# A change to a kernel

A Trainium2 kernel in Tile for eight cores. Each change is traced through the code before it is run; then its result is given, and at the end why.

## The inputs

From the reference program:

~~~python
D_MODEL = 2048
BATCH = 1
SEQ = 256
DEPTH = 2
N_MIXERS = 2
PLE_DIM = 256
CONV_K = 31
FFN_CONV_K = 3
D_FF = 5632
DIFF_HEAD_DIM = 128
DIFF_HEADS = D_MODEL // (2 * DIFF_HEAD_DIM)
Q_BLOCK = 128
N_CONV_LAYERS = (DEPTH + 1) // 2
N_ATTN_LAYERS = DEPTH // 2
RMS_EPS = 1e-6
LN_EPS = 1e-5
MASK_VALUE = -1e30
kernel_name = "hybrid_conformer_conv_diff_attn_convffn"
_drawn_inputs = setup_float32
def setup_float32(seed: int = 0) -> dict:
    key = jax.random.key(0)
    ks = jax.random.split(key, 32)
    D, F, dh = D_MODEL, D_FF, DIFF_HEAD_DIM
    na, nb = N_CONV_LAYERS, N_ATTN_LAYERS
    nrm = lambda k, shape, s: jax.random.normal(k, shape, jnp.float32) * s
    gain = lambda k, shape: 1.0 + 0.05 * jax.random.normal(k, shape, jnp.float32)
    return {
        "x": nrm(ks[0], (BATCH, SEQ, D), 1.0),
        "p": nrm(ks[1], (DEPTH, BATCH, SEQ, PLE_DIM), 1.0),
        "pre_mix_g": gain(ks[2], (DEPTH, D)),
        "post_mix_g": gain(ks[3], (DEPTH, D)),
        "conv_w_pw1": nrm(ks[4], (na, D, 2 * D), D ** -0.5),
        "conv_b_pw1": nrm(ks[5], (na, 2 * D), 0.02),
        "conv_w_dw": nrm(ks[6], (na, CONV_K, D), CONV_K ** -0.5),
        "conv_b_dw": nrm(ks[7], (na, D), 0.02),
        "conv_ln_g": gain(ks[8], (na, D)),
        "conv_ln_b": nrm(ks[9], (na, D), 0.02),
        "conv_w_pw2": nrm(ks[10], (na, D, D), D ** -0.5),
        "conv_b_pw2": nrm(ks[11], (na, D), 0.02),
        "attn_w_qkv": nrm(ks[12], (nb, D, 3 * D), D ** -0.5),
        "attn_lambda_q1": nrm(ks[13], (nb, dh), 0.1),
        "attn_lambda_k1": nrm(ks[14], (nb, dh), 0.1),
        "attn_lambda_q2": nrm(ks[15], (nb, dh), 0.1),
        "attn_lambda_k2": nrm(ks[16], (nb, dh), 0.1),
        "attn_subln_g": gain(ks[17], (nb, 2 * dh)),
        "attn_w_o": nrm(ks[18], (nb, D, D), D ** -0.5),
        "pre_ffn_g": gain(ks[19], (DEPTH, D)),
        "post_ffn_g": gain(ks[20], (DEPTH, D)),
        "ffn_w_in": nrm(ks[21], (DEPTH, D, 2 * F), D ** -0.5),
        "ffn_w_dw": nrm(ks[22], (DEPTH, FFN_CONV_K, 2 * F), FFN_CONV_K ** -0.5),
        "ffn_w_out": nrm(ks[23], (DEPTH, F, D), F ** -0.5),
        "ple_pre_g": gain(ks[24], (DEPTH, D)),
        "ple_w_gate": nrm(ks[25], (DEPTH, D, D), D ** -0.5),
        "ple_b_gate": nrm(ks[26], (DEPTH, D), 0.02),
        "ple_w_proj": nrm(ks[27], (DEPTH, PLE_DIM, D), PLE_DIM ** -0.5),
        "ple_post_g": gain(ks[28], (DEPTH, D)),
    }
def setup_float32(seed=0):
    import zlib
    import numpy as np
    out = dict(_drawn_inputs(seed))
    spreads = {}
    factors = {'attn_lambda_q1': 64.0,
     'attn_lambda_k1': 54.752,
     'attn_subln_g': 2.691,
     'ple_pre_g': 4.48,
     'ple_b_gate': 24.143,
     'attn_lambda_q2': 6.281,
     'attn_lambda_k2': 6.853}
    for name, (base, spread) in spreads.items():
        noise = np.random.default_rng([zlib.crc32(name.encode()), seed]).standard_normal(out[name].shape)
        drawn = base * np.exp(spread * noise) if base else spread * noise
        out[name] = __import__('jax').numpy.asarray(drawn.astype(out[name].dtype))
    for name, factor in factors.items():
        out[name] = (out[name] * factor).astype(out[name].dtype)
    return out
def setup_inputs():
    return {k: jnp.asarray(v).astype(jnp.bfloat16) for k, v in setup_float32(0).items()}
~~~

## The kernel

This version passes the check below. Parts that the changes do not touch are left out, as marked.

~~~python
import math
from concourse import mybir
import concourse.bass as bass
G = [list(range(8))]
X8 = ("core_a", "core_b", "hbm")
AF = mybir.ActivationFunctionType
OP = mybir.AluOpType
AX = mybir.AxisListType
BF = mybir.dt.bfloat16
FP = mybir.dt.float32
EPS = 1e-6
LN_EPS = 1e-5
KC = 16
LAMBDA_INIT = 0.8 - 0.6 * math.exp(-0.3 * 1)
def input_shard_spec():
    return {
# ... lines 17 to 21 left out
        "attn_w_o": (None, X8, None),
        "ffn_w_out": (None, X8, None),
        "ple_w_gate": (None, None, X8),
# ... lines 25 to 27 left out
def kernel(tc, ins, outs):
# ... lines 29 to 32 left out
    from contextlib import ExitStack
    with ExitStack() as es:
        const = es.enter_context(tc.sbuf_pool(name="const", bufs=1))
        w4 = es.enter_context(tc.sbuf_pool(name="w4", bufs=17))
        w5 = es.enter_context(tc.sbuf_pool(name="w5", bufs=11))
        gat = es.enter_context(tc.sbuf_pool(name="gat", bufs=2))
        wk = es.enter_context(tc.sbuf_pool(name="wk", bufs=2))
        sm = es.enter_context(tc.sbuf_pool(name="sm", bufs=2))
        ps_acc = es.enter_context(tc.psum_pool(name="psacc", bufs=4))
# ... lines 42 to 47 stand in the diff
        xv = ins["x"][0].rearrange("(a b) d -> a b d", a=2)
        for hf in range(2):
            nc.sync.dma_start(out=xrow[hf * 16:(hf + 1) * 16, :], in_=xv[hf, bass.ds(pid_s * 16, 16), :])
        garow = [const.tile([96, 128], BF, name=f"garow{i}") for i in range(2)]
        gnames = ["pre_mix_g", "post_mix_g", "pre_ffn_g", "post_ffn_g", "ple_pre_g", "ple_post_g"]
        for i, n in enumerate(gnames):
            nc.scalar.dma_start(out=garow[i // 3][(i % 3) * 32:(i % 3) * 32 + 32, :],
                                in_=ins[n].rearrange("l (c p) -> (l c) p", p=128))
        lrow = const.tile([16, 128], BF, name="lrow")
        bp = ins["conv_b_pw1"]
        r2 = lambda ap: ap.rearrange("l (j p) -> (l j) p", p=128)
        nc.scalar.dma_start(out=lrow[0:2, :], in_=r2(bp[:, bass.ds(pid_a * 256, 256)]))
        nc.scalar.dma_start(out=lrow[2:4, :], in_=r2(bp[:, bass.ds(pid_a * 256 + 2048, 256)]))
        nc.gpsimd.dma_start(out=lrow[4:6, :], in_=r2(ins["conv_b_dw"]))
        nc.gpsimd.dma_start(out=lrow[6:8, :], in_=r2(ins["conv_ln_g"]))
        nc.gpsimd.dma_start(out=lrow[8:10, :], in_=r2(ins["conv_ln_b"]))
        nc.gpsimd.dma_start(out=lrow[10:14, :], in_=r2(ins["ple_b_gate"]))
        nc.gpsimd.dma_start(out=lrow[14:16, :], in_=r2(ins["attn_subln_g"]))
        b2row = const.tile([16, 128], BF, name="b2row")
        nc.gpsimd.dma_start(out=b2row[:], in_=ins["conv_b_pw2"].rearrange("l (c p) -> (l c) p", p=128))
        dwrow = set2[0:31, 1408:1664]
        nc.scalar.dma_start(out=dwrow, in_=ins["conv_w_dw"][0])
        fdrow = set2[0:6, 0:1408]
        fdv = ins["ffn_w_dw"].rearrange("l k f -> (l k) f")
        nc.scalar.dma_start(out=fdrow[:, 0:704], in_=fdv[:, bass.ds(pid_a * 704, 704)])
        nc.scalar.dma_start(out=fdrow[:, 704:768], in_=fdv[:, bass.ds(pid_a * 704 + 5632 + 640, 64)])
        nc.scalar.dma_start(out=fdrow[:, 768:1408], in_=fdv[:, bass.ds(pid_a * 704 + 5632, 640)])
        prow = set1[:, 0:1024].rearrange("p (a b) -> p a b", a=4)
        nc.scalar.dma_start(out=prow, in_=ins["p"].rearrange("l b (h t) d -> t (l b h) d", t=128))
        lamrow = set1[:, 1024:1536].rearrange("p (a b) -> p a b", a=4)
        for i, n in enumerate(["attn_lambda_q1", "attn_lambda_k1", "attn_lambda_q2", "attn_lambda_k2"]):
            nc.gpsimd.dma_start(out=lamrow[:, i, :], in_=ins[n][0].partition_broadcast(128))
        hist = []
        def wload(out, in_, pace=True):
# ... lines 82 to 88 left out
            hist.append(i)
        def cols(name, l, off, width, stepper=256):
            kper = 2048 // width
            ts = []
            src = ins[name][l].rearrange("(k p) f -> p k f", p=128)
            for u in range(KC // kper):
                t = w4.tile([128, kper, width], BF, tag="w4", name=f"{name}{l}_{off}_{u}")
                sl = src[:, u * kper:(u + 1) * kper, :]
                if stepper:
                    sl = sl[:, :, bass.ds(pid_s * stepper + off, width)]
                wload(t[:], sl)
                ts.append(t)
            return lambda k, a, b: ts[k // kper][:, k % kper, a:b]
        def rows(name, l, starts):
            ts = []
            for s in starts:
                t = w4.tile([128, 2048], BF, tag="w4", name=f"{name}{l}_{s}")
                wload(t[:], ins[name][l, s:s + 128, :])
                ts.append(t)
            return ts
        def load_win(l):
            ts = []
            src = ins["ffn_w_in"][l].rearrange("(k p) f -> p k f", p=128)
            for u in range(8):
                t = w5.tile([128, 2, 1408], BF, tag="w5", name=f"win{l}_{u}")
                for d, so, n in ((0, 0, 704), (704, 5632 + 640, 64), (768, 5632, 640)):
                    wload(t[:, :, d:d + n], src[:, 2 * u:2 * u + 2, bass.ds(pid_s * 704 + so, n)], pace=(n > 64))
                ts.append(t)
            return ts
        WOUT = [0, 128, 256, 384, 512, 576]
        pw1_src = ins["conv_w_pw1"][0].rearrange("(k p) f -> p k f", p=128)
        pw1 = []
        for u in range(4):
            t = w4.tile([128, 4, 512], BF, tag="w4", name=f"pw1_{u}")
            for h in range(2):
                wload(t[:, :, h * 256:(h + 1) * 256],
                      pw1_src[:, 4 * u:4 * u + 4, bass.ds(pid_s * 256 + h * 2048, 256)])
            pw1.append(t)
        wproj = const.tile([128, 2, 2, 256], BF, name="wproj")
# ... lines 128 to 148 stand in the diff
        nc.vector.memset(onesLN[:], 1.0 / (2048 * 16))
# ... lines 150 to 172 stand in the diff
            nc.scalar.activation(e, e, AF.Exp, scale=-1.0)
        def sig_mul(out, e, x):
            recip1p(e)
            nc.vector.tensor_mul(out, x, e)
        hst = [const.tile([128, KC, 16], FP, name=f"hst{i}") for i in range(2)]
        def bc_t(ap):
# ... lines 179 to 212 stand in the diff
        def reduce_tokens(hf, psb, bias=None):
            src = wk.tile([128, 2048], BF, tag="a2a_s", name="a2a_s")
            for n in range(4):
                if n % 2:
                    nc.vector.tensor_copy(src[:, n * 512:(n + 1) * 512], psb[n][:])
                else:
                    nc.scalar.activation(src[:, n * 512:(n + 1) * 512], psb[n][:], AF.Copy)
            rx = wk.tile([128, 2048], BF, tag="a2a_r", name="a2a_r")
            with tc.collective(replica_groups=G, shared_outs=[rx[:]], sems=1) as cc:
# ... lines 222 to 227 stand in the diff
                mm(y[:, c, :], rx[:, c * 128:(c + 1) * 128], msum[:])
            if bias is None:
                return y
            yb = sm.tile([128, KC, 16], FP, tag="yb", name="yb")
# ... lines 232 to 255 stand in the diff
        wq = cols("attn_w_qkv", 0, 0, 256)
        wkk = cols("attn_w_qkv", 0, 2048, 256)
        wv = cols("attn_w_qkv", 0, 4096, 256)
        wo = rows("attn_w_o", 0, [0, 128])
# ... lines 260 to 302 stand in the diff
        nc.vector.memset(z[:, :, 0:2], 0.0)
        def hk(g, k):
            return g[:, :, k, :]
# ... lines 306 to 311 stand in the diff
                th = wk.tile([128, 128], FP, tag="t5", bufs=8, name="th")
                a2 = wk.tile([128, 128], FP, tag="t5", bufs=8, name="a2")
                nc.scalar.activation(th[:], ps[:, 2 + j, :], AF.Exp, bias=lvh[:, BG + j:BG + j + 1], scale=-1.0)
# ... lines 315 to 330 stand in the diff
            ss = wk.tile([16, 256], FP, tag="t1k", bufs=4, name="ss")
            nc.vector.tensor_copy(ss[:], st[0:16, 0:256])
            sr = wk.tile([128, 256], FP, tag="t1k", bufs=4, name="sr")
            with tc.collective(replica_groups=G, shared_outs=[sr[:]], sems=1) as cc:
                inc = cc.remote_dma_broadcast_einops(sr[:], ss[:], remote_sem=cc.sems[0], repeat="R p f -> S (R p) f")
                cc.wait_inc(cc.sems[0], inc, acquire=[sr[:]])
# ... lines 337 to 342 stand in the diff
            m = wk.tile([128, 3, 128], FP, tag="lnm", name="lnm")
            nc.vector.tensor_copy(m[:, 0, :], mu)
            nc.vector.tensor_mul(m[:, 1, :], m[:, 0, :], m[:, 0, :])
            nc.vector.tensor_sub(m[:, 2, :], st[:, 128:256], m[:, 1, :])
            nc.vector.tensor_scalar_max(m[:, 2, :], m[:, 2, :], 0.0)
            nc.scalar.activation(m[:, 2, :], m[:, 2, :], AF.Ln, bias=epsc[:, 1:2])
            nc.scalar.activation(m[:, 2, :], m[:, 2, :], AF.Exp, scale=-0.5)
            v = wk.tile([128, 2, 128], FP, tag="t1k", bufs=4, name="lnv")
            nc.vector.tensor_sub(v[:], u[:, 0, :, :], m[:, 0:1, :].to_broadcast([128, 2, 128]))
            nc.vector.tensor_mul(v[:], v[:], m[:, 2:3, :].to_broadcast([128, 2, 128]))
            s = wk.tile([128, 2, 128], BF, tag="t5", bufs=8, name="lns")
            for j in range(2):
                nc.scalar.activation(v[:, j, :], v[:, j, :], AF.Identity, bias=lv[:, LNB + j:LNB + j + 1], scale=lv[:, LNG + j:LNG + j + 1])
# ... lines 356 to 366 stand in the diff
        for hf in range(2):
            nc.vector.memset(act[hf][0:64, 5, :], 0.0)
        GROUPS = [[0, 5, 1, 6], [2, 7, 3, 8], [4, 9, 10]]
        def ffn(l, hf):
            g = hT[hf]
# ... lines 372 to 377 stand in the diff
                            lhs = w[:, k % 2, ct * 128:(ct + 1) * 128]
                        elif ct < 10:
                            lhs = w[:, k % 2, 768 + (ct - 5) * 128:768 + (ct - 4) * 128]
                        else:
                            lhs = w[:, k % 2, 640:768]
                        mm(ps[:, i, :], lhs, hk(g, k), start=(k == 0), stop=(k == KC - 1))
                n = len(grp)
                zo = gi * 4
                nc.scalar.activation(z[:, zo:zo + n, 2 + hf * 128:2 + (hf + 1) * 128], ps[:, 0:n, :], AF.Copy)
                acc = wk.tile([128, 4, 128], FP, tag="t2k", bufs=3, name="facc")
                for i, ct in enumerate(grp):
                    zz = z[:, zo + i, :]
                    o = hf * 128
                    wv3 = fdc[:, ct, l * 3:l * 3 + 3]
                    nc.vector.tensor_scalar_mul(acc[:, i, :], zz[:, o:o + 128], wv3[:, 0:1])
                    nc.vector.scalar_tensor_tensor(acc[:, i, :], zz[:, o + 1:o + 129], wv3[:, 1:2], acc[:, i, :], OP.mult, OP.add)
                    nc.vector.scalar_tensor_tensor(acc[:, i, :], zz[:, o + 2:o + 130], wv3[:, 2:3], acc[:, i, :], OP.mult, OP.add)
                sg = wk.tile([128, 2, 128], FP, tag="t1k", bufs=4, name="sg")
                if gi < 2:
                    nc.scalar.activation(sg[:], acc[:, 0::2, :], AF.Exp, scale=-1.0)
                    nc.vector.tensor_mul(acc[:, 1::2, :], acc[:, 0::2, :], acc[:, 1::2, :])
                    sig_mul(act[hf][:, 2 * gi:2 * gi + 2, :], sg[:], acc[:, 1::2, :])
                else:
                    sh = wk.tile([128, 128], FP, tag="t5", bufs=8, name="sh")
                    nc.scalar.activation(sg[:, 0, :], acc[:, 0, :], AF.Exp, scale=-1.0)
                    nc.scalar.activation(sg[64:128, 1, :], acc[0:64, 2, :], AF.Exp, scale=-1.0)
                    nc.scalar.activation(sh[64:128, :], acc[0:64, 2, :], AF.Copy)
                    nc.vector.tensor_mul(acc[:, 1, :], acc[:, 0, :], acc[:, 1, :])
# ... lines 406 to 415 stand in the diff
            for j in range(2):
                th = wk.tile([128, 128], FP, tag="t5", bufs=8, name="th")
                nc.scalar.activation(th[:], ps[:, j, :], AF.Exp, bias=lvh[:, BGATE + 2 * l + j:BGATE + 2 * l + j + 1], scale=-1.0)
                recip1p(th[:])
                nc.vector.tensor_mul(src[:, :, j, :], projh[:, l, j, hf * 128:(hf + 1) * 128].rearrange("p (s t) -> p s t", t=16),
                                        th[:].rearrange("p (s t) -> p s t", t=16))
            rx = wk.tile([128, 8, 32], BF, tag="t5", bufs=8, name="pl_r")
            with tc.collective(replica_groups=G, shared_outs=[rx[:]], sems=1) as cc:
                inc = cc.remote_dma_broadcast_einops(rx[:], src[:].rearrange("p s j t -> p s (j t)"), remote_sem=cc.sems[0],
                                                     rearrange="R p S f -> S p R f")
                cc.wait_inc(cc.sems[0], inc, acquire=[rx[:]])
            return rx[:].rearrange("p r (j t) -> p (r j) t", t=16)
        qT = const.tile([128, 2, 256], BF, name="qT")
        kT = const.tile([128, 2, 256], BF, name="kT")
        vt = const.tile([128, 2, 256], BF, name="vt")
        scale = 128 ** -0.5
        def qkv(hf):
# ... lines 433 to 438 stand in the diff
            nc.vector.tensor_copy(qT[:, :, sl], ps[:, 0:2, :])
            nc.scalar.activation(kT[:, :, sl], ps[:, 2:4, :], AF.Copy)
# ... lines 441 to 450 stand in the diff
        def attend(hf):
# ... lines 452 to 457 stand in the diff
            nc.vector.tensor_add(s[:, :, 0:kw], ps[:, :, 0:kw], mask[:, None, 256 - kw:256].to_broadcast([128, 2, kw]))
            mx = wk.tile([128, 2], FP, tag="mx", name="mx")
            nc.vector.tensor_reduce(out=mx[:], in_=s[:, :, 0:kw], axis=AX.X, op=OP.max)
            nc.vector.tensor_scalar_mul(mx[:], mx[:], -scale)
            sm_ = wk.tile([128, 2], FP, tag="smx", name="smx")
            for c in range(2):
                nc.scalar.activation(s[:, c, 0:kw], s[:, c, 0:kw], AF.Exp, bias=mx[:, c:c + 1], scale=scale, accum_out=sm_[:, c:c + 1])
            rc = wk.tile([128, 2], FP, tag="rc", name="rc")
            nc.vector.reciprocal(rc[:], sm_[:])
            nc.vector.tensor_mul(rc[:], rc[:], lams[:, 0:2])
# ... lines 468 to 484 stand in the diff
            r = wk.tile([128, 128], FP, tag="t5", bufs=8, name="orstd")
            nc.scalar.activation(r[:], st[:, 0:128], AF.Ln, bias=lams[:, 3:4])
            nc.scalar.activation(r[:], r[:], AF.Exp, scale=-0.5)
# ... lines 488 to 515 stand in the diff
                for i in range(4):
                    mm(ps[0:16, i * 128:(i + 1) * 128], ho[:, n * 4 + i, :], ident[:])
                if n % 2:
                    nc.vector.tensor_copy(ob[:, n * 512:(n + 1) * 512], ps[0:16, :])
                else:
                    nc.scalar.activation(ob[:, n * 512:(n + 1) * 512], ps[0:16, :], AF.Copy)
            rx = wk.tile([128, 2048], BF, tag="a2a_r", name="a2a_f")
            with tc.collective(replica_groups=G, shared_outs=[rx[:]], sems=1) as cc:
# ... lines 524 to 541 stand in the diff
~~~

## The check

Each version is built for the chip and then run in the instruction-level simulator with its race detector on. The run must end, and the outputs must be finite and agree with the reference within bounds. A version can fail by a data race, a semaphore race, a deadlock, NaN or inf, wrong values, a read of memory that it has not written, or a refusal by the build. The simulator fills memory that was never written with NaN and refuses most reads of bytes that still belong to an earlier tile. Tile gives a tile its slot at its first write; tiles of one tag take their slots in the order in which the code first writes them, while other ready work may be reordered; a deadlock over slots is found when the kernel is built.

## Change 1, to the kernel above

~~~diff
--- before.py
+++ after.py
@@ -42,6 +42,15 @@
         ps_mm = es.enter_context(tc.psum_pool(name="psmm", bufs=2))
         ps_ch = es.enter_context(tc.psum_pool(name="psch", bufs=2))
         nc.scalar.preload_act_table_set("natural_log_exp_and_others")
+        ident = const.tile([128, 128], BF, name="ident")
+        nc.gpsimd.memset(ident[:], 0.0)
+        nc.gpsimd.affine_select(out=ident[:], in_=ident[:], compare_op=OP.not_equal, fill=1.0, base=0,
+                                pattern=[[-1, 128]], channel_multiplier=1)
+        onesD = const.tile([128, 128], BF, name="onesD")
+        nc.vector.memset(onesD[:], 1.0 / 2048)
+        epsc = const.tile([128, 2], FP, name="epsc")
+        nc.vector.memset(epsc[:, 0:1], EPS)
+        nc.vector.memset(epsc[:, 1:2], LN_EPS)
         xrow = w4.tile([32, 2048], BF, tag="w4", name="xrow")
         set1 = w4.tile([128, 2048], BF, tag="w4", name="set1")
         set2 = w4.tile([128, 2048], BF, tag="w4", name="set2")
@@ -128,21 +137,12 @@
         for l in range(2):
             wload(wproj[:, l, :, :], ins["ple_w_proj"][l].rearrange("(k p) f -> p k f", p=128))
         pw2 = rows("conv_w_pw2", 0, [0, 128])
-        ident = const.tile([128, 128], BF, name="ident")
-        nc.gpsimd.memset(ident[:], 0.0)
-        nc.gpsimd.affine_select(out=ident[:], in_=ident[:], compare_op=OP.not_equal, fill=1.0, base=0,
-                                pattern=[[-1, 128]], channel_multiplier=1)
         mask = const.tile([128, 256], FP, name="mask")
         nc.gpsimd.memset(mask[:], 0.0)
         nc.gpsimd.affine_select(out=mask[:, 128:256], in_=mask[:, 128:256], compare_op=OP.is_ge, fill=-1e30, base=0,
                                 pattern=[[-1, 128]], channel_multiplier=1)
-        onesD = const.tile([128, 128], BF, name="onesD")
-        nc.vector.memset(onesD[:], 1.0 / 2048)
         ones256 = const.tile([128, 128], BF, name="ones256")
         nc.vector.memset(ones256[:], 1.0 / 256)
-        epsc = const.tile([128, 2], FP, name="epsc")
-        nc.vector.memset(epsc[:, 0:1], EPS)
-        nc.vector.memset(epsc[:, 1:2], LN_EPS)
         onesF = const.tile([128, 16], FP, name="onesF")
         nc.vector.memset(onesF[:], 1.0)
         onesLN = const.tile([128, 128], FP, name="onesLN")
@@ -150,23 +150,37 @@
         msum = const.tile([128, 16], BF, name="msum")
         with nc.allow_low_precision(reason="0/1 selector"):
             nc.vector.tensor_reduce(out=msum[:], in_=ident[:].rearrange("p (r t) -> p t r", t=16), axis=AX.X, op=OP.add)
+        pe = [0.0]
         def mm(out, lhsT, rhs, start=True, stop=True):
+            n = 1
+            for d in rhs.shape[1:]:
+                n *= d
+            pe[0] += max(27.0, n * 0.52) * (4 if rhs.dtype == FP else 1)
             nc.tensor.matmul(out, lhsT, rhs, start=start, stop=stop)
+        def run(streams):
+            t = 0.0
+            live = []
+            for i, g in enumerate(streams):
+                lag, prio = next(g)
+                live.append([lag, prio, i, g])
+            while live:
+                can = [e for e in live if e[1] >= 0 and e[0] <= t]
+                e = min(can, key=lambda e: (e[1], e[2])) if can else min(live, key=lambda e: (e[0], e[1], e[2]))
+                t = max(t, e[0])
+                pe[0] = 0.0
+                try:
+                    lag, prio = next(e[3])
+                except StopIteration:
+                    live.remove(e)
+                    t += pe[0]
+                    continue
+                t += pe[0]
+                e[0], e[1] = t + lag, prio
         gv = const.tile([128, 6, 2, KC], FP, name="gv")
-        for i in range(2):
-            pt = ps_ch.tile([128, 512], FP, tag="ch", name="pt")
-            mm(pt[:, :96], garow[i][:], ident[0:96, 0:96])
-            nc.vector.tensor_copy(gv[:, 3 * i:3 * i + 3, :, :].rearrange("p a b c -> p (a b c)"), pt[:, :96])
+        pt = ps_ch.tile([128, 512], FP, tag="ch", name="pt")
+        mm(pt[:, :32], garow[0][0:32, :], ident[0:32, 0:32])
+        nc.vector.tensor_copy(gv[:, 0, :, :].rearrange("p b c -> p (b c)"), pt[:, :32])
         G_PREMIX, G_POSTMIX, G_PREFFN, G_POSTFFN, G_PLEPRE, G_PLEPOST = range(6)
-        lv = const.tile([128, 32], FP, name="lv")
-        pt = ps_ch.tile([128, 512], FP, tag="ch", name="pt")
-        mm(pt[:, 0:16], lrow[:], ident[0:16, 0:16])
-        mm(pt[:, 16:32], b2row[:], ident[0:16, 0:16])
-        nc.vector.tensor_copy(lv[:], pt[:, 0:32])
-        BA, BG, BDW, LNG, LNB, BGATE, SUBG, B2 = 0, 2, 4, 6, 8, 10, 14, 16
-        lvh = const.tile([128, 16], FP, name="lvh")
-        nc.vector.tensor_scalar_mul(lvh[:], lv[:, 0:16], -1.0)
-        nc.vector.tensor_scalar_mul(lv[:, SUBG:SUBG + 2], lv[:, SUBG:SUBG + 2], 1.0 - LAMBDA_INIT)
         def recip1p(e):
             nc.vector.tensor_scalar_min(e, e, 1e18)
             nc.scalar.activation(e, e, AF.Ln, bias=1.0)
@@ -179,34 +193,35 @@
             return ap[:, None, :].to_broadcast([128, KC, 16])
         def bc_c(ap):
             return ap[:, :, None].to_broadcast([128, KC, 16])
-        def rstd_of(src):
+        def rstd_of(src, lag):
             sq = sm.tile([128, KC, 16], BF, tag="sq", name="sq")
             nc.scalar.activation(sq[:], src, AF.Square)
             st = ps_ch.tile([128, 512], FP, tag="ch", name="st")
+            yield (lag, 0)
             for c in range(KC):
                 mm(st[:, 0:16], onesD[:], sq[:, c, :], start=(c == 0), stop=(c == KC - 1))
             r = sm.tile([128, 16], FP, tag="rstd", name="r")
             nc.scalar.activation(r[:], st[:, 0:16], AF.Ln, bias=epsc[:, 0:1])
             nc.scalar.activation(r[:], r[:], AF.Exp, scale=-0.5)
             return r
-        def prenorm_gather(hf, gi, l):
+        def prenorm_gather(hf, gi, l, lag=1700):
             h = hst[hf]
             hg = sm.tile([128, KC, 16], FP, tag="hg", name="hg")
             nc.vector.tensor_mul(hg[:], h[:], bc_c(gv[:, gi, l, :]))
-            r = rstd_of(h[:])
+            r = yield from rstd_of(h[:], lag)
             hn = sm.tile([128, KC, 16], BF, tag="hn", name="hn")
             nc.vector.tensor_mul(hn[:], hg[:], bc_t(r[:]))
-            return gather(hn, hf)
+            hT[hf] = gather(hn, hf)
         def gather(hn, hf):
             g = gat.tile([128, 8, KC, 16], BF, tag=f"g{hf}", name=f"g{hf}", bufs=1)
             with tc.collective(replica_groups=G, shared_outs=[g[:]], sems=1) as cc:
                 inc = cc.remote_dma_broadcast_einops(g[:], hn[:], remote_sem=cc.sems[0], repeat="R p c t -> S p R c t")
                 cc.wait_inc(cc.sems[0], inc, acquire=[g[:]])
             return g
-        def postnorm(hf, y, gi, l):
+        def postnorm(hf, y, gi, l, lag=500):
             h = hst[hf]
             yg = sm.tile([128, KC, 16], FP, tag="yg", name="yg")
-            r = rstd_of(y)
+            r = yield from rstd_of(y, lag)
             nc.vector.tensor_mul(yg[:], y, bc_c(gv[:, gi, l, :]))
             nc.vector.tensor_mul(yg[:], yg[:], bc_t(r[:]))
             nc.vector.tensor_add(h[:], h[:], yg[:])
@@ -222,6 +237,7 @@
                 inc = cc.remote_dma_broadcast_einops(rx[:], src[:], remote_sem=cc.sems[0],
                                                      rearrange="R (S a) f -> S (R a) f", sizes={"S": 8, "R": 8, "a": 16})
                 cc.wait_inc(cc.sems[0], inc, acquire=[rx[:]])
+            yield (A2A_LAG, 0)
             yp = ps_ch.tile([128, 512], FP, tag="ch", name="yp")
             y = yp[:, 0:256].rearrange("p (c t) -> p c t", t=16)
             for c in range(KC):
@@ -232,24 +248,29 @@
             nc.vector.tensor_add(yb[:], y, bc_c(bias))
             return yb[:]
         hT = [None, None]
-        for hf in range(2):
+        A2A_LAG = 3400
+        GATHER_LAG = 3500
+        def stage0(hf):
             yp = ps_ch.tile([128, 512], FP, tag="ch", name="x0")
             for c in range(KC):
                 mm(yp[:, c * 16:(c + 1) * 16], xrow[:, c * 128:(c + 1) * 128], ident[0:32, hf * 16:(hf + 1) * 16])
             nc.vector.tensor_copy(hst[hf][:].rearrange("p c t -> p (c t)"), yp[:, 0:256])
-            hT[hf] = prenorm_gather(hf, G_PREMIX, 0)
+            yield from prenorm_gather(hf, G_PREMIX, 0, 900)
         dwc = const.tile([128, 2, 31], FP, name="dwc")
-        pt = ps_ch.tile([128, 512], FP, tag="ch", name="pt")
-        for j in range(2):
-            mm(pt[:, j * 31:(j + 1) * 31], dwrow[:, j * 128:(j + 1) * 128], ident[0:31, 0:31])
-        nc.vector.tensor_copy(dwc[:].rearrange("p a b -> p (a b)"), pt[:, 0:62])
         diag = [w5.tile([128, 22, 128], BF, tag="w5", name=f"diag{i}") for i in range(3)]
         def diag_of(j, tap):
             i = j * 31 + tap
             return diag[i // 22][:, i % 22, :]
-        for j in range(2):
-            for tap in range(31):
-                nc.vector.tensor_scalar_mul(diag_of(j, tap), ident[:], dwc[:, j, tap:tap + 1])
+        lv = const.tile([128, 32], FP, name="lv")
+        BA, BG, BDW, LNG, LNB, BGATE, SUBG, B2 = 0, 2, 4, 6, 8, 10, 14, 16
+        lvh = const.tile([128, 16], FP, name="lvh")
+        fdc = const.tile([128, 11, 6], FP, name="fdc")
+        pT = const.tile([128, 2, 2, 256], BF, name="pT")
+        projh = const.tile([128, 2, 2, 256], BF, name="projh")
+        lam2 = const.tile([128, 2], FP, name="lam2")
+        lame = const.tile([128, 2], FP, name="lame")
+        lams = const.tile([128, 4], FP, name="lams")
+        lt = const.tile([128, 3], FP, name="lt")
         win = [load_win(0), None]
         wout = [rows("ffn_w_out", 0, WOUT), None]
         wgate = [cols("ple_w_gate", 0, 0, 256, 0), None]
@@ -260,43 +281,61 @@
         win[1] = load_win(1)
         wout[1] = rows("ffn_w_out", 1, WOUT)
         wgate[1] = cols("ple_w_gate", 1, 0, 256, 0)
-        fdc = const.tile([128, 11, 6], FP, name="fdc")
-        pt = ps_ch.tile([128, 512], FP, tag="ch", name="pt")
-        for j in range(5):
-            mm(pt[:, j * 6:j * 6 + 6], fdrow[:, j * 128:(j + 1) * 128], ident[0:6, 0:6])
-            mm(pt[:, (5 + j) * 6:(5 + j) * 6 + 6], fdrow[:, 768 + j * 128:768 + (j + 1) * 128], ident[0:6, 0:6])
-        mm(pt[:, 60:66], fdrow[:, 640:768], ident[0:6, 0:6])
-        nc.vector.tensor_copy(fdc[:].rearrange("p a b -> p (a b)"), pt[:, 0:66])
-        pT = const.tile([128, 2, 2, 256], BF, name="pT")
-        projh = const.tile([128, 2, 2, 256], BF, name="projh")
-        for l in range(2):
+        def prep_small():
             pt = ps_ch.tile([128, 512], FP, tag="ch", name="pt")
-            for h in range(2):
-                for k in range(2):
-                    mm(pt[:, k * 256 + h * 128:k * 256 + (h + 1) * 128], prow[:, l * 2 + h, k * 128:(k + 1) * 128], ident[:])
-            nc.vector.tensor_copy(pT[:, l, :, :].rearrange("p a b -> p (a b)"), pt[:])
+            for j in range(2):
+                mm(pt[:, j * 31:(j + 1) * 31], dwrow[:, j * 128:(j + 1) * 128], ident[0:31, 0:31])
+            nc.vector.tensor_copy(dwc[:].rearrange("p a b -> p (a b)"), pt[:, 0:62])
+            nc.gpsimd.affine_select(out=diag[0][:], in_=dwc[:, 0, 0:22, None].to_broadcast([128, 22, 128]), compare_op=OP.is_equal, fill=0.0,
+                                    base=0, pattern=[[0, 22], [-1, 128]], channel_multiplier=1)
+            nc.gpsimd.affine_select(out=diag[1][:], in_=dwc[:, :, :].rearrange("p a b -> p (a b)")[:, 22:44, None].to_broadcast([128, 22, 128]), compare_op=OP.is_equal, fill=0.0,
+                                    base=0, pattern=[[0, 22], [-1, 128]], channel_multiplier=1)
+            nc.gpsimd.affine_select(out=diag[2][:, 0:18, :], in_=dwc[:, 1, 13:31, None].to_broadcast([128, 18, 128]), compare_op=OP.is_equal, fill=0.0,
+                                    base=0, pattern=[[0, 18], [-1, 128]], channel_multiplier=1)
             pt = ps_ch.tile([128, 512], FP, tag="ch", name="pt")
-            for j in range(2):
-                for k in range(2):
-                    mm(pt[:, j * 256:(j + 1) * 256], wproj[:, l, k, j * 128:(j + 1) * 128], pT[:, l, k, :],
-                       start=(k == 0), stop=(k == 1))
-            nc.scalar.activation(projh[:, l, :, :].rearrange("p a b -> p (a b)"), pt[:], AF.Copy)
-        lam2 = const.tile([128, 2], FP, name="lam2")
-        ltmp = wk.tile([128, 2, 128], FP, tag="t1k", bufs=4, name="ltmp")
-        nc.vector.tensor_mul(ltmp[:], lamrow[:, 0::2, :], lamrow[:, 1::2, :])
-        nc.vector.tensor_reduce(out=lam2[:], in_=ltmp[:], axis=AX.X, op=OP.add)
-        lame = const.tile([128, 2], FP, name="lame")
-        nc.scalar.activation(lame[:], lam2[:], AF.Exp)
-        lams = const.tile([128, 4], FP, name="lams")
-        lt = const.tile([128, 3], FP, name="lt")
-        nc.vector.tensor_sub(lt[:, 0:1], lame[:, 1:2], lame[:, 0:1])
-        nc.vector.tensor_scalar_add(lt[:, 0:1], lt[:, 0:1], -LAMBDA_INIT)
-        nc.scalar.activation(lt[:, 1:2], lt[:, 0:1], AF.Abs)
-        nc.vector.tensor_scalar_add(lt[:, 1:2], lt[:, 1:2], 1.0)
-        nc.vector.reciprocal(lams[:, 0:1], lt[:, 1:2])
-        nc.vector.tensor_mul(lams[:, 1:2], lt[:, 0:1], lams[:, 0:1])
-        nc.vector.tensor_mul(lt[:, 2:3], lams[:, 0:1], lams[:, 0:1])
-        nc.vector.tensor_scalar_mul(lams[:, 3:4], lt[:, 2:3], EPS)
+            mm(pt[:, :96], garow[0][:], ident[0:96, 0:96])
+            mm(pt[:, 96:192], garow[1][:], ident[0:96, 0:96])
+            nc.vector.tensor_copy(gv[:, 1:6, :, :].rearrange("p a b c -> p (a b c)"), pt[:, 32:192])
+            pt = ps_ch.tile([128, 512], FP, tag="ch", name="pt")
+            mm(pt[:, 0:16], lrow[:], ident[0:16, 0:16])
+            mm(pt[:, 16:32], b2row[:], ident[0:16, 0:16])
+            nc.vector.tensor_copy(lv[:], pt[:, 0:32])
+            nc.vector.tensor_scalar_mul(lvh[:], lv[:, 0:16], -1.0)
+            nc.vector.tensor_scalar_mul(lv[:, SUBG:SUBG + 2], lv[:, SUBG:SUBG + 2], 1.0 - LAMBDA_INIT)
+        def prep_late():
+            yield (15000, 1)
+            pt = ps_ch.tile([128, 512], FP, tag="ch", name="pt")
+            for j in range(5):
+                mm(pt[:, j * 6:j * 6 + 6], fdrow[:, j * 128:(j + 1) * 128], ident[0:6, 0:6])
+                mm(pt[:, (5 + j) * 6:(5 + j) * 6 + 6], fdrow[:, 768 + j * 128:768 + (j + 1) * 128], ident[0:6, 0:6])
+            mm(pt[:, 60:66], fdrow[:, 640:768], ident[0:6, 0:6])
+            nc.vector.tensor_copy(fdc[:].rearrange("p a b -> p (a b)"), pt[:, 0:66])
+            for l in range(2):
+                yield (0, 1)
+                pt = ps_ch.tile([128, 512], FP, tag="ch", name="pt")
+                for h in range(2):
+                    for k in range(2):
+                        mm(pt[:, k * 256 + h * 128:k * 256 + (h + 1) * 128], prow[:, l * 2 + h, k * 128:(k + 1) * 128], ident[:])
+                nc.vector.tensor_copy(pT[:, l, :, :].rearrange("p a b -> p (a b)"), pt[:])
+                yield (900, 1)
+                pt = ps_ch.tile([128, 512], FP, tag="ch", name="pt")
+                for j in range(2):
+                    for k in range(2):
+                        mm(pt[:, j * 256:(j + 1) * 256], wproj[:, l, k, j * 128:(j + 1) * 128], pT[:, l, k, :],
+                           start=(k == 0), stop=(k == 1))
+                nc.scalar.activation(projh[:, l, :, :].rearrange("p a b -> p (a b)"), pt[:], AF.Copy)
+            ltmp = wk.tile([128, 2, 128], FP, tag="t1k", bufs=4, name="ltmp")
+            nc.vector.tensor_mul(ltmp[:], lamrow[:, 0::2, :], lamrow[:, 1::2, :])
+            nc.vector.tensor_reduce(out=lam2[:], in_=ltmp[:], axis=AX.X, op=OP.add)
+            nc.scalar.activation(lame[:], lam2[:], AF.Exp)
+            nc.vector.tensor_sub(lt[:, 0:1], lame[:, 1:2], lame[:, 0:1])
+            nc.vector.tensor_scalar_add(lt[:, 0:1], lt[:, 0:1], -LAMBDA_INIT)
+            nc.scalar.activation(lt[:, 1:2], lt[:, 0:1], AF.Abs)
+            nc.vector.tensor_scalar_add(lt[:, 1:2], lt[:, 1:2], 1.0)
+            nc.vector.reciprocal(lams[:, 0:1], lt[:, 1:2])
+            nc.vector.tensor_mul(lams[:, 1:2], lt[:, 0:1], lams[:, 0:1])
+            nc.vector.tensor_mul(lt[:, 2:3], lams[:, 0:1], lams[:, 0:1])
+            nc.vector.tensor_scalar_mul(lams[:, 3:4], lt[:, 2:3], EPS)
         u_g = const.tile([128, 2, 30 + 256], BF, name="u_g")
         nc.vector.memset(u_g[:, :, 0:30], 0.0)
         z = const.tile([128, 11, 2 + 256], BF, name="z")
@@ -306,6 +345,7 @@
         def pw1_glu(hf):
             ps = ps_mm.tile([128, 4, 128], FP, tag="mm", name="pw1ps")
             for c4 in (2, 3, 0, 1):
+                yield (GATHER_LAG if c4 == 2 else 0, 2)
                 for k in range(KC):
                     mm(ps[:, c4, :], pw1[k // 4][:, k % 4, c4 * 128:(c4 + 1) * 128], hk(hT[hf], k), start=(k == 0), stop=(k == KC - 1))
             for j in range(2):
@@ -315,16 +355,19 @@
                 nc.scalar.activation(a2[:], ps[:, j, :], AF.Identity, bias=lv[:, BA + j:BA + j + 1])
                 sig_mul(u_g[:, j, 30 + hf * 128:30 + (hf + 1) * 128], th[:], a2[:])
         uc = [None, None]
+        CONV_LAG = 2200
         lnx = [None, None]
         def conv31(hf):
             ps = ps_mm.tile([128, 4, 128], FP, tag="mm", name="cvps")
             u = wk.tile([128, 2, 2, 128], FP, tag="t2k", bufs=3, name="uc")
             for j in range(2):
+                yield (CONV_LAG if j == 0 else 0, 1)
                 for tap in range(31):
                     mm(ps[:, j, :], diag_of(j, tap), u_g[:, j, hf * 128 + tap:hf * 128 + tap + 128], start=(tap == 0), stop=(tap == 30))
                 nc.scalar.activation(u[:, 0, j, :], ps[:, j, :], AF.Identity, bias=lv[:, BDW + j:BDW + j + 1])
             nc.vector.tensor_mul(u[:, 1, :, :], u[:, 0, :, :], u[:, 0, :, :])
             uc[hf] = u
+            yield (1200, 0)
             st = ps_ch.tile([128, 512], FP, tag="ch", name="lnst")
             for j in range(2):
                 mm(st[0:16, 0:256], onesF[:], u[:, :, j, :], start=(j == 0), stop=(j == 1))
@@ -337,6 +380,7 @@
             lnx[hf] = sr
         def ln_pw2(hf):
             u = uc[hf]
+            yield (2500, 0)
             st = ps_ch.tile([128, 512], FP, tag="ch", name="lnt")
             mm(st[:, 0:256], onesLN[:], lnx[hf][:])
             mu = st[:, 0:128]
@@ -356,11 +400,17 @@
             e = wk.tile([128, 2, 128], FP, tag="t1k", bufs=4, name="lne")
             nc.scalar.activation(e[:], v[:], AF.Exp, scale=-1.0)
             sig_mul(s[:], e[:], v[:])
-            return row_parallel([s[:, j, :] for j in range(2)], pw2)
-        def row_parallel(lhs, w):
+            return (yield from row_parallel([s[:, j, :] for j in range(2)], pw2, 5800, 1))
+        def row_parallel(lhs, w, lag, prio, early=0):
             psb = [ps_acc.tile([128, 512], FP, tag="acc", name=f"acc{n}") for n in range(4)]
-            for k in range(len(lhs)):
-                for n in range(4):
+            for n in range(4):
+                if early:
+                    yield (300 if n == 0 else 0, prio)
+                    for k in range(early):
+                        mm(psb[n][:], lhs[k], w[k][:, n * 512:(n + 1) * 512], start=(k == 0), stop=False)
+            for n in range(4):
+                yield ((lag, prio) if n == 0 else (0, 0))
+                for k in range(early, len(lhs)):
                     mm(psb[n][:], lhs[k], w[k][:, n * 512:(n + 1) * 512], start=(k == 0), stop=(k == len(lhs) - 1))
             return psb
         act = [const.tile([128, 6, 128], BF, name=f"act{i}") for i in range(2)]
@@ -372,6 +422,7 @@
             for gi, grp in enumerate(GROUPS):
                 ps = ps_mm.tile([128, 4, 128], FP, tag="mm", name="wips")
                 for i, ct in enumerate(grp):
+                    yield (GATHER_LAG if gi + i == 0 else 0, 3)
                     for k in range(KC):
                         w = win[l][k // 2]
                         if ct < 5:
@@ -406,10 +457,11 @@
                     sig_mul(act[hf][:, 4, :], sg[:, 0, :], acc[:, 1, :])
                     nc.vector.tensor_mul(sh[64:128, :], sh[64:128, :], acc[64:128, 2, :])
                     sig_mul(act[hf][64:128, 5, :], sg[64:128, 1, :], sh[64:128, :])
-            return row_parallel([act[hf][:, k, :] for k in range(6)], wout[l])
+            return (yield from row_parallel([act[hf][:, k, :] for k in range(6)], wout[l], 1500, 2, early=4))
         def ple(l, hf):
             ps = ps_mm.tile([128, 4, 128], FP, tag="mm", name="plps")
             for j in range(2):
+                yield (GATHER_LAG if j == 0 else 0, 1)
                 for k in range(KC):
                     mm(ps[:, j, :], wgate[l](k, j * 128, (j + 1) * 128), hk(hT[hf], k), start=(k == 0), stop=(k == KC - 1))
             src = wk.tile([128, 8, 2, 16], BF, tag="t5", bufs=8, name="pl_s")
@@ -433,6 +485,7 @@
             ps = ps_mm.tile([128, 4, 128], FP, tag="mm", name="qkps")
             for c in range(4):
                 w = wq if c < 2 else wkk
+                yield (GATHER_LAG if c == 0 else 0, 2)
                 for k in range(KC):
                     mm(ps[:, c, :], w(k, (c % 2) * 128, (c % 2 + 1) * 128), hk(hT[hf], k), start=(k == 0), stop=(k == KC - 1))
             sl = slice(hf * 128, (hf + 1) * 128)
@@ -441,10 +494,12 @@
             pv = ps_mm.tile([128, 4, 128], FP, tag="mm", name="vps")
             pvv = pv[:].rearrange("p a b -> p (a b)")
             for j in range(2):
+                yield (0, 2)
                 for k in range(KC):
                     mm(pv[:, j, :], wv(k, j * 128, (j + 1) * 128), hk(hT[hf], k), start=(k == 0), stop=(k == KC - 1))
             vT = wk.tile([128, 2, 128], BF, tag="t5", bufs=8, name="vT")
             nc.scalar.activation(vT[:], pv[:, 0:2, :], AF.Copy)
+            yield (800, 1)
             for j in range(2):
                 mm(pv[:, 2 + j, :], vT[:, j, :], ident[:])
             nc.vector.tensor_copy(vt[:, hf, :], pvv[:, 256:512])
@@ -452,6 +507,7 @@
             nk = hf + 1
             kw = nk * 128
             ps = ps_mm.tile([128, 2, 256], FP, tag="mm", name="scps")
+            yield (100, 1)
             for c in range(2):
                 mm(ps[:, c, 0:kw], qT[:, c, hf * 128:(hf + 1) * 128], kT[:, c, 0:kw])
             s = wk.tile([128, 2, 256], FP, tag="t2k", bufs=3, name="s")
@@ -468,17 +524,20 @@
             nc.vector.tensor_scalar_mul(s[:, 1, 0:kw], s[:, 1, 0:kw], rc[:, 1:2])
             wt = wk.tile([128, 256], BF, tag="t5", bufs=8, name="wt")
             nc.vector.scalar_tensor_tensor(wt[:, 0:kw], s[:, 0, 0:kw], rc[:, 0:1], s[:, 1, 0:kw], OP.mult, OP.add)
+            yield (4100, 0)
             tp = ps_mm.tile([128, 4, 128], FP, tag="mm", name="tps")
             for b in range(nk):
                 mm(tp[:, b, :], wt[:, b * 128:(b + 1) * 128], ident[:])
             wT = wk.tile([128, 2, 128], BF, tag="t5", bufs=8, name="wT")
             nc.vector.tensor_copy(wT[:, 0:nk, :], tp[:, 0:nk, :])
+            yield (500, 0)
             op_ = ps_mm.tile([128, 4, 128], FP, tag="mm", name="ops")
             for j in range(2):
                 for b in range(nk):
                     mm(op_[:, j, :], vt[:, b, j * 128:(j + 1) * 128], wT[:, b, :], start=(b == 0), stop=(b == nk - 1))
             sq = wk.tile([128, 2, 128], BF, tag="t5", bufs=8, name="osq")
             nc.scalar.activation(sq[:], op_[:, 0:2, :], AF.Square)
+            yield (500, 0)
             st = ps_ch.tile([128, 512], FP, tag="ch", name="ost")
             for j in range(2):
                 mm(st[:, 0:128], ones256[:], sq[:, j, :], start=(j == 0), stop=(j == 1))
@@ -488,28 +547,25 @@
             oT = wk.tile([128, 2, 128], BF, tag="t5", bufs=8, name="oT")
             for j in range(2):
                 nc.vector.scalar_tensor_tensor(oT[:, j, :], op_[:, j, :], lv[:, SUBG + j:SUBG + j + 1], r[:], OP.mult, OP.mult)
-            return row_parallel([oT[:, j, :] for j in range(2)], wo)
-        for hf in range(2):
-            pw1_glu(hf)
-            conv31(hf)
-        for hf in range(2):
-            psb = ln_pw2(hf)
-            y = reduce_tokens(hf, psb, bias=lv[:, B2:B2 + 16])
-            postnorm(hf, y, G_POSTMIX, 0)
-            hT[hf] = prenorm_gather(hf, G_PREFFN, 0)
-        def ffn_block(l, hf):
-            psb = ffn(l, hf)
-            y = reduce_tokens(hf, psb)
-            postnorm(hf, y, G_POSTFFN, l)
-            hT[hf] = prenorm_gather(hf, G_PLEPRE, l)
-        def ple_block(l, hf):
-            y = ple(l, hf)
-            postnorm(hf, y, G_PLEPOST, l)
-            if l == 0:
-                hT[hf] = prenorm_gather(hf, G_PREMIX, 1)
+            return (yield from row_parallel([oT[:, j, :] for j in range(2)], wo, 1500, 1))
+        done = set()
+        def until(key):
+            while key not in done:
+                yield (300, 9)
+        def chain(hf, psb, gpost, lpost, gpre, lpre, bias=None):
+            y = yield from reduce_tokens(hf, psb, bias=bias)
+            yield from postnorm(hf, y, gpost, lpost)
+            yield from prenorm_gather(hf, gpre, lpre)
+        def ffn_ple(l, hf):
+            psb = yield from ffn(l, hf)
+            done.add(("ffn", l, hf))
+            yield from chain(hf, psb, G_POSTFFN, l, G_PLEPRE, l)
+            y = yield from ple(l, hf)
+            yield from postnorm(hf, y, G_PLEPOST, l, 4400)
         def final(hf):
             ho = sm.tile([128, KC, 16], BF, tag="hn", name="ho")
             nc.vector.tensor_copy(ho[:], hst[hf][:])
+            yield (1900, 0)
             ob = wk.tile([16, 2048], BF, tag="a2a_s", bufs=2, name="ob")
             for n in range(4):
                 ps = ps_acc.tile([128, 512], FP, tag="acc", name="fin")
@@ -524,18 +580,25 @@
                 inc = cc.remote_dma_broadcast_einops(rx[:], ob[:], remote_sem=cc.sems[0], repeat="R a f -> S (R a) f")
                 cc.wait_inc(cc.sems[0], inc, acquire=[rx[:]])
             nc.sync.dma_start(out=out_d[0, hf * 128:(hf + 1) * 128, :], in_=rx[:])
-        for hf in range(2):
-            ffn_block(0, hf)
-        for hf in range(2):
-            ple_block(0, hf)
-        for hf in range(2):
-            qkv(hf)
-            psb = attend(hf)
-            y = reduce_tokens(hf, psb)
-            postnorm(hf, y, G_POSTMIX, 1)
-            hT[hf] = prenorm_gather(hf, G_PREFFN, 1)
-        for hf in range(2):
-            ffn_block(1, hf)
-        for hf in range(2):
-            ple_block(1, hf)
-            final(hf)
+        def half(hf):
+            yield (0, hf)
+            yield from stage0(hf)
+            if hf == 0:
+                prep_small()
+            yield from pw1_glu(hf)
+            yield from conv31(hf)
+            psb = yield from ln_pw2(hf)
+            yield from chain(hf, psb, G_POSTMIX, 0, G_PREFFN, 0, bias=lv[:, B2:B2 + 16])
+            if hf:
+                yield from until(("ffn", 0, 0))
+            yield from ffn_ple(0, hf)
+            yield from prenorm_gather(hf, G_PREMIX, 1)
+            yield from qkv(hf)
+            psb = yield from attend(hf)
+            yield from chain(hf, psb, G_POSTMIX, 1, G_PREFFN, 1)
+            if hf:
+                yield from until(("ffn", 1, 0))
+            yield from ffn_ple(1, hf)
+            yield from final(hf)
+        with tc.manual_schedule(engines={mybir.EngineType.PE}):
+            run([half(0), half(1), prep_late()])
~~~

### Trace

1. Hunks in order.
- Lines 42-56: `ident`, `onesD`, `epsc` move to the top; the old copies go.
- 150 ff.: `mm` counts PE time; `run` interleaves generators; only `gv[:, 0]` is built early (tag "ch").
- 179-235: `rstd_of`, `prenorm_gather`, `postnorm`, `reduce_tokens` become generators; `hT[hf]` is set inside.
- 249-: `stage0` becomes a function; the `dwc` and `diag` writes leave this place, while `diag = [w5.tile(...)]` stays; the other const tiles are only declared.
- 281-: `prep_small` writes `dwc`, `diag` (by `affine_select`, tag "w5"), `gv[:, 1:6]`, `lv`, `lvh`; `prep_late` writes `fdc`, `pT`, `projh`, `lams`.
- Later: yields in the stages; `row_parallel` goes n-outer with `early=4` for the FFN (4 "acc" banks); `half`, `until`, `manual_schedule` on PE.

2. Are the moved constants written before their reads? `ident` is filled before `msum` and before `mm(pt[:, :32], garow[0][0:32, :], ident[0:32, 0:32])`. `pt[:, 0:32]` gives gain 0 for both layers. Later, columns 0:96 and 96:192 are produced and 32:192 copied, 160 columns = 5*2*16. The shapes match.

3. Does half 1 read `lv` or `dwc` before `prep_small` is emitted? In `run`, half 0 goes first to its rstd yield (t=432, ready 1332). Half 1 then does the same (t=864, ready 1764). Nothing is ready, so half 0 at 1332 resumes, finishes its gather and calls `prep_small()` before its next yield. Half 1's first `lvh` read comes much later, in `pw1_glu`. Half 1's `prenorm_gather` reads only `gv[:, 0]`. That order closes the question.

4. Is `prep_late` emitted before `ffn`? It becomes ready at 15000 with priority 1. Half 0's four pw1 slices of about 1065 end near 9732 and its conv slices of 2063 end near 17054. `fdc` follows at about 17351 and the last projection at about 26073. Half 0 reaches its first FFN slice near 42200. Closed.

5. Is the new `affine_select` legal and right? It runs on GpSimd from `dwc` in SBUF into SBUF, so PSUM is not involved. With `pattern=[[0, 22], [-1, 128]]` and `channel_multiplier=1` the test value is partition minus column; equality keeps the tap value and everything else becomes 0. That is the old `ident * dwc`. Taps 0:22, 22:44 and 44:62 (j=1, taps 13:31) cover all 62. The values are right.

6. Which w5 slots do those writes get? The pool is `w5 ... bufs=11` with the single tag "w5". Before the change the `diag` tiles were written ahead of `load_win(0)`: 3 + 8 = 11, exactly the pool; `win[1]` then took slots as `diag` and `win[0]` were released. After the change the three `w5.tile(...)` calls still stand before `win = [load_win(0), None]`, but a call takes no slot. The first writes now lie in `prep_small`, which executes inside `run([...])`, at the very end of the code.

7. The first-write order of tag "w5" is therefore `win0_0..7`, then `win1_0..7` from `win[1] = load_win(1)`, then `diag0..2`. Walk the 11 slots. `win0_0..7` take 8. `win1_0..2` take the last 3. `win1_3` needs a slot to be released. Since `win1_0..2` are read only in layer 1, the first tile to be released must be one of `win0_*`, after both halves' `ffn(0, hf)`.

8. Can `ffn(0, 0)` run without `diag`? `half` runs `conv31` before `ln_pw2`, `chain` and `ffn_ple(0, hf)`. `conv31` issues `mm(ps[:, j, :], diag_of(j, tap), ...)`, so its output, the LayerNorm, the gather and every layer 0 FFN matmul depend on `diag`. Thus `diag0` waits behind `win1_3..7`, `win1_3` waits for the release of a `win0` tile, and that release waits for `diag`. The cycle is closed, independent of timing, DMA speed or PE order.

9. Could reordering break it? Other ready work may be reordered, but tiles of one tag are first written in code order, so `diag` cannot pass `win1`. Even with that rule loosened, `diag` also waits on `dwc`, and weight loads could fill all 11 slots first. The body of `wload` is largely left out; its visible call passes `t[:]` and the source slice and ends in `hist.append(i)`. A pacing edge there would delay loads but would not move `diag` ahead in the tag's order.

10. Is the w4 pool in the same state? `xrow`, `set1`, `set2` (3), `pw1` (4), `pw2` (2), `wout[0]` (6) and `wgate[0]` (2) make 17, and all are written by loads in code order. `wq` waits for a release, and `xrow` is released once both `stage0` calls have run; those need only w4 tiles already loaded. No cycle starts there.

11. Can "acc" lock through `early=4`? By `run`'s clock half 0's layer 1 early part starts near 136426, and two banks are written when half 1's `wo` part becomes ready at 137759 with priority 1. Half 1 needs four tiles with two slots left. Its first two are complete after their own matmuls, and the ScalarE and VectorE copies in `reduce_tokens` release them without later PE work, so its third and fourth tiles can follow. Near 168256 half 0's `fin` tiles meet one held bank and three free ones. Tight, but no cycle is found.

12. Are accumulations in "mm" banks broken by interleaving? Each half has its own tile, and two live tiles never share a bank. Within a tile a slice finishes its matmuls before the next one's `start` clears the bank's bits, and the Trainium skill's PSUM page says such a start clears only bits, not data. Complete columns survive. In `row_parallel`, `start=(k == 0)` occurs once per bank, and the resumed part begins at k=4 with start false.

13. Does `z` keep its halo? Half 1's layer 0 FFN waits by `until(("ffn", 0, 0))`, and by the clock ends near 97100; half 0's layer 1 FFN begins near 117223. Half 1 reads the columns in time, and `kT` and `vt` of half 0 are written by about 97233, before half 1 attends near 128106.

14. Weighing: the values, shapes and emission order hold up. The certain fault is the w5 slot cycle of steps 7 and 8, found when slots are assigned at build time, before any data moves. The "acc" overlap is only a possibility and closes. The forecast is a deadlock. The remaining doubt is the hidden part of `wload`.

Verdict before the run: it deadlocks (chance of passing: 14 in 100).

### Result

The version deadlocked.

~~~text
concourse.bass_interp.DeadlockException: Deadlock detected!
Tile attn_w_qkv0_0_1_269 (needed by I-270, InstDMACopy from kernel.py::91) is waiting for a slot of tag 'w4' of pool 'w4' (bufs=17); all of that tag's slots are held by attn_w_qkv0_0_0_267, conv_w_pw20_0_183, conv_w_pw20_128_185, ffn_w_out0_0_251, ffn_w_out0_128_253, ffn_w_out0_256_255, ffn_w_out0_384_257, ffn_w_out0_512_259, ffn_w_out0_576_261, ple_w_gate0_0_0_263, ple_w_gate0_0_1_265, pw1_0_168, pw1_1_171, pw1_2_174, pw1_3_177, set1_137, set2_138.
If the tiles on a line above must be live at the same time, raise bufs= for their tag or give some of them another tag.
Core 0, ins I-272, InstDMACopy from kernel.py::91 deadlocked waiting for instruction I-270, InstDMACopy from kernel.py::91 to start in instruction I-272
Core 0, ins I-274, InstDMACopy from kernel.py::91 deadlocked waiting for instruction I-270, InstDMACopy from kernel.py::91 to complete in instruction I-274
Core 0, ins I-282, InstDMACopy from kernel.py::91 deadlocked waiting for instruction I-278, InstDMACopy from kernels/tile_own_edc812ae
~~~

## Trying a fix

Steps 7 and 8 found it. The message shows the stall upstream in w4: attn_w_qkv0_0_1 (I-270) waits while pw1_0..3, set1 and set2 hold slots, with I-272 and I-274 behind it; win1 likely queues there too, and diag follows win1. The message is cut. Giving diag an early first write restores the order.

~~~diff
--- before.py
+++ after.py
@@ -259,4 +259,6 @@
         dwc = const.tile([128, 2, 31], FP, name="dwc")
         diag = [w5.tile([128, 22, 128], BF, tag="w5", name=f"diag{i}") for i in range(3)]
+        for i in range(3):
+            nc.vector.memset(diag[i][:, 0, 0:2], 0.0)
         def diag_of(j, tap):
             i = j * 31 + tap
~~~

The three small memsets are the first writes of tag w5, so diag0..2 and win0_0..7 fill its 11 slots and win1 follows. The later affine_select writes cover the two columns again and every tap that conv31 reads. SBUF use does not grow; a separate pool would add 16896 bytes per partition. The remaining risk is a hidden cycle over PSUM slots: two halves may each hold a "ch" tile across the yield in postnorm, or all four "acc" tiles across the early part. Chance of passing: 75 in 100.

The patched version passed the check.

The run confirms that an early first write of `diag` clears the deadlock; the patched version was not run on a chip. It shows no PSUM cycle, but does not test other timings. The patch cures the fault and keeps `prep_small` in place, at the price of three extra memsets that `affine_select` overwrites. Filling `dwc` and `diag` before `win = [load_win(0), None]` was another place to mend. That `win1` queues behind the blocked load rests on left-out lines.

## Why change 1 failed

Tiles of one tag are first written in code order, and PE keeps its emitted order under `manual_schedule`; under these two rules the late first writes of `diag` deadlock the build, and the stall that the message reports is in w4.

`xrow` frees one w4 slot, which the first `wq` tile takes. The next release must come from the tiles loaded before it. By `run`'s clock `conv31(0)` is emitted at about 12927, before half 1's fourth pw1 slice, which reads all four `pw1` tiles, and before `prep_late`, which reads `set1` and the `fdrow` part of `set2`. So PE frees none of them until `diag` is written. `diag` comes after `win1` in its tag, and `win1` is coded after `wq`; that its loads wait behind the blocked `wq` load is inferred, since most of `wload` is left out. Had the loads passed, `win1_3` would still have waited in w5.

Before the change, the multiplications that filled `diag` stood ahead of `load_win(0)`, so `diag` had its slots before any `win` load.

On a chip. The build stops while the instructions are being ordered, so no program exists and nothing reaches a chip.

The trace in hindsight. The forecast of a deadlock was right, though the reported slot is in w4, not w5. Steps 6 to 8 found the deciding edit: diag's first writes fall behind `win1`. Their w5 cycle also follows from code order, but the message does not report it; the patched version lacks it.

Step 10's conclusion "No cycle starts there" is false as a clearance of w4. Its premise that `xrow` is released is true, but that is one slot. `wq` alone is two tiles (2048/256 = 8, 16/8 = 2), and `wkk`, `wv` and `wo` are six more; the wait of the second `wq` tile is the one that the message reports. Step 14's "The certain fault is the w5 slot cycle" names a cycle that code order does close, but not the wait that the message reports.

The PE lines of steps 11 to 13 stand unaltered in the patched version, which passed. Step 9 touched left-out `wload` lines and said so.

To carry over. When a tile's first write moves into a function called later, redo the first-write order of its tag against loads that stay behind, and follow the blocked consumer through the fixed PE order into every other pool whose tiles it keeps live, counting each loader's tiles.
